# A change to a kernel

A Trainium2 kernel in raw Bass. Each change is traced through the code before it is run; then its result is given, and at the end why.

## The inputs

From the reference program:

~~~python
D_MODEL = 1024
BATCH = 1
SEQ = 128
DEPTH = 1
DEC_BATCH = 1
DEC_SEQ = 512
PAST_LEN = 128
GRID_W = 64
N_HEADS = 8
N_KV_HEADS = 2
GROUP = N_HEADS // N_KV_HEADS
HEAD_DIM = 64
ATTN_WIDTH = N_HEADS * HEAD_DIM
KV_WIDTH = N_KV_HEADS * HEAD_DIM
WINDOW = 128
BLOCK = 128
ROPE_THETA = 10000.0
AXIS_DIM = HEAD_DIM // 2
AXIS_FREQS = AXIS_DIM // 2
CONV_CH = D_MODEL - ATTN_WIDTH
CONV_K = 31
CONV_PAD = CONV_K // 2
IN_WIDTH = ATTN_WIDTH + 2 * KV_WIDTH + 2 * CONV_CH
MIX_WIDTH = ATTN_WIDTH + CONV_CH
N_KEYS = 128
N_EXPERTS = N_KEYS * N_KEYS
PEER_HEADS = 8
PEER_QDIM = 256
PEER_HALF = PEER_QDIM // 2
PEER_TOPK = 16
PEER_TOKEN_BLOCK = 128
EPS = 1e-6
kernel_name = "hybrid_dit_swa_conformer_peer_step"
_drawn_inputs = setup_inputs
def setup_inputs(seed: int = 0) -> dict:
    key = jax.random.key(seed)
    ks = jax.random.split(key, 24)
    f = jnp.float32
    n = lambda k, shape, s: jax.random.normal(k, shape, f) * s
    return {
        "x_prompt": n(ks[0], (BATCH, SEQ, D_MODEL), 1.0),
        "x_sample": n(ks[1], (DEC_BATCH, DEC_SEQ, D_MODEL), 1.0),
        "cache_k": n(ks[2], (DEC_BATCH, DEPTH, PAST_LEN, N_KV_HEADS, HEAD_DIM), 1.0),
        "cache_v": n(ks[3], (DEC_BATCH, DEPTH, PAST_LEN, N_KV_HEADS, HEAD_DIM), 1.0),
        "c": n(ks[4], (DEC_BATCH, D_MODEL), 1.0),
        "c_ctx": n(ks[5], (D_MODEL,), 1.0),
        "norm1": 1.0 + n(ks[6], (DEPTH, D_MODEL), 0.01),
        "norm2": 1.0 + n(ks[7], (DEPTH, D_MODEL), 0.01),
        "w_ada": n(ks[8], (DEPTH, D_MODEL, 6 * D_MODEL), 0.5 * D_MODEL ** -0.5),
        "b_ada": n(ks[9], (DEPTH, 6 * D_MODEL), 0.02),
        "w_in": n(ks[10], (DEPTH, D_MODEL, IN_WIDTH), D_MODEL ** -0.5),
        "w_out": n(ks[11], (DEPTH, MIX_WIDTH, D_MODEL), MIX_WIDTH ** -0.5),
        "q_norm": 1.0 + n(ks[12], (DEPTH, HEAD_DIM), 0.01),
        "k_norm": 1.0 + n(ks[13], (DEPTH, HEAD_DIM), 0.01),
        "attn_sink": n(ks[14], (DEPTH, N_HEADS), 0.5),
        "conv_dw": n(ks[15], (DEPTH, CONV_K, CONV_CH), CONV_K ** -0.5),
        "conv_dw_b": n(ks[16], (DEPTH, CONV_CH), 0.02),
        "conv_ln_g": 1.0 + n(ks[17], (DEPTH, CONV_CH), 0.01),
        "conv_ln_b": n(ks[18], (DEPTH, CONV_CH), 0.02),
        "conv_pw": n(ks[19], (DEPTH, CONV_CH, CONV_CH), CONV_CH ** -0.5),
        "peer_wq": n(ks[20], (DEPTH, D_MODEL, PEER_HEADS * PEER_QDIM), D_MODEL ** -0.5),
        "peer_keys": n(ks[21], (DEPTH, PEER_HEADS, 2, N_KEYS, PEER_HALF), PEER_HALF ** -0.5),
        "peer_u": n(ks[22], (DEPTH, N_EXPERTS, D_MODEL), D_MODEL ** -0.5),
        "peer_v": n(ks[23], (DEPTH, N_EXPERTS, D_MODEL), 1.0),
    }
def setup_inputs(seed=0):
    import zlib
    import numpy as np
    out = dict(_drawn_inputs(seed))
    spreads = {}
    factors = {'cache_k': 3.197,
     'cache_v': 11.356,
     'norm1': 5.718,
     'norm2': 11.131,
     'q_norm': 8.0,
     'k_norm': 5.518,
     'attn_sink': 8.0,
     'conv_dw_b': 4.348,
     'conv_ln_g': 36.58,
     'conv_ln_b': 17.754}
    for name, (base, spread) in spreads.items():
        noise = np.random.default_rng([zlib.crc32(name.encode()), seed]).standard_normal(out[name].shape)
        drawn = base * np.exp(spread * noise) if base else spread * noise
        out[name] = __import__('jax').numpy.asarray(drawn.astype(out[name].dtype))
    for name, factor in factors.items():
        out[name] = (out[name] * factor).astype(out[name].dtype)
    return out
~~~

## The kernel

This version passes the check below. Parts that the changes do not touch are left out, as marked.

~~~python
from contextlib import ExitStack
import concourse.bass as bass
from concourse import mybir
F32 = mybir.dt.float32
F32R = mybir.dt.float32r
BF16 = mybir.dt.bfloat16
U32 = mybir.dt.uint32
ACT = mybir.ActivationFunctionType
ALU = mybir.AluOpType
AX_X = mybir.AxisListType.X
P = 128
D = 1024
# ... lines 13 to 15 left out
TILES = N // P
TP = TILES - 1
ORDER = (4, 3, 2, 1, 0)
N_GATHER = 2
N_DENSE = TILES - N_GATHER
ND = N_DENSE * P
HEADS, KV, HD = 8, 2, 64
# ... lines 23 to 28 left out
PH = 8
SB = 2 * PH
TOP = 16
SLOTS = PH * TOP
# ... lines 33 to 37 left out
CAND = sum(n * w for _, n, w in RUNS)
EARLY = TOP // 2
# ... lines 40 to 42 left out
N_EARLY = sum(n * (w1 - w0) for _, n, w0, w1 in EARLY_RUNS)
def rank_ranges():
    starts = {i: sum(TOP // (r + 1) for r in range(i)) for i in range(TOP)}
    at = [starts[i] + j for i0, n, w0, w1 in ID_RUNS for i in range(i0, i0 + n) for j in range(w0, w1)]
    rank = [(i + 1) * (j + 1) for i0, n, w0, w1 in ID_RUNS for i in range(i0, i0 + n) for j in range(w0, w1)]
    assert sorted(at) == list(range(CAND)) and all((r <= EARLY) == (k < N_EARLY) for k, r in enumerate(rank))
# ... lines 49 to 62 left out
QK_BLOCK = [b for b, (kind, _) in enumerate(IN_KINDS) if kind in "kq"]
# ... lines 64 to 69 left out
def in_block(b):
    return IN_SEQ[b] if b < 2 else N_LEAD + b - 2 + ADA_H * sum(len(MID_HALVES.get(a, ())) for a in range(b))
# ... lines 72 to 80 left out
C_END = C_AT + CAND
COLS = 32
M_SH1, M_SC1, M_G1, M_SH2, M_SC2, M_G2 = (8 * i for i in range(6))
GSTEPS = SLOTS // 16
NUMBER_STEPS = 2 + len(ID_RUNS)
HEAD_STEPS = 2 * 5 * TILES + len(RUNS) + 5 * TILES + 2
TOP_STEPS = 2 * 5 * TILES + len(RUNS) + 4 * TILES
N_SUMMED = TILES - N_GATHER
GR = 4
GB = 16
JB = 8
STEPS = KEYS // JB
# ... lines 93 to 98 stand in the diff
        if t == TP:
            spans, m0 = [(0, True, TP, 1)], 2
        elif t == 0:
            spans, m0 = [(0, True, 0, 2), (2, False, 0, 1)], 2
        elif t == T_L // P - 1:
            spans, m0 = [(0, False, 0, 1), (1, True, t - 1, 2)], 0
        else:
            spans, m0 = [(0, True, t - 1, 3), (3, False, 0, 1)], 1
        units.append((t, pair, spans, m0, sum(s[3] for s in spans)))
    return units
UNITS = attention_units()
N_UNITS = len(UNITS)
SQ_UNIT = 6
TAP_OPS = TAPS + 1
def build(nc, x_in, wblk, vecs, consts, kctx, vctx, keys, table, ublk, vtab, y_out, o_k, o_v):
    ctx = ExitStack()
    with ctx:
        def sb(name, shape, dt=F32):
            return ctx.enter_context(nc.sbuf_tensor(name, shape, dt))
        def sem(name):
            return ctx.enter_context(nc.semaphore(name))
# ... lines 120 to 127 left out
        idxu = sb("idxu", [P, TILES, SLOTS], U32)
        gw = sb("gw", [P, TILES, SLOTS])
        ef = sb("ef", [P, TILES, SLOTS])
        h2tok = sb("h2tok", [P, N_GATHER, D])
        bestf = sb("bestf", [P, TILES, 2, TOP])
        top = sb("top", [P, TILES, TOP])
        topi = sb("topi", [P, TILES, TOP], U32)
        topf = sb("topf", [P, TILES, TOP], BF16)
        den = sb("den", [P, TILES * PH])
        rr = sb("rr", [P, QK, KV * TILES])
        mx, nm, sd, rs, es, rd = (sb(n, [P, 3, 4]) for n in ("mx", "nm", "sd", "rs", "es", "rd"))
        ixr = sb("ixr", [P, 2, 8], U32)
# ... lines 140 to 177 left out
        best, besti = view(21504, TILES, 2, TOP), view(21664, TILES, 2, TOP).bitcast(U32)
        scr = view(25344, 2, TILES, P)
        best_less = view(19776, TILES)
        hit_early, hit_late = view(13824, TILES, N_EARLY, EARLY), view(14624, TILES, CAND, EARLY)
        place_early, place_late = (view(c0, TILES * EARLY * n // 2).bitcast(BF16).rearrange("p (t n k) -> p t n k", t=TILES, n=n)
                                   for c0, n in ((22784, N_EARLY), (23184, CAND)))
        half_early, half_late = view(22784, TILES, EARLY, N_EARLY // 2), view(23184, TILES, EARLY, CAND // 2)
        cand, cand2, eid = view(17824, TILES, CAND), view(18080, TILES, CAND), view(35456, TILES, CAND)
        last_early, last_late = view(35712, N_GATHER, N_EARLY, EARLY), view(36032, N_GATHER, CAND, EARLY)
        half_last_early, half_last_late = view(37312, N_GATHER, EARLY, N_EARLY // 2), view(37472, N_GATHER, EARLY, CAND // 2)
        ex = view(18608, TILES, PH, TOP)
        count = view(19248, CAND * EARLY // 2).bitcast(BF16).rearrange("p (n k) -> p n k", n=CAND)
# ... lines 190 to 194 left out
        uraw, vraw = view(5120, 2, 2, DC, P), view(19456, 2, 2, D)
        rows = view(11264, GR, 2 * D)
# ... lines 197 to 201 left out
        whi, uhi, vhi = split("whi", 0, [P, 2, ND]), split("uhi", 768, [P, 2, DC, P]), split("vhi", 3072, [P, 2, D])
        ulo, vlo, wlo = split("ulo", 5120, [P, 4, DC, P]), split("vlo", 19456, [P, 4, D]), split("wlo", 36864, [P, 4, ND])
# ... lines 204 to 207 left out
        psum = ctx.enter_context(nc.psum_tensor("psum", [P, 8, 512], F32))
        def bank(b, n=1):
            return psum[:, b:b + n, :].rearrange("p a n -> p (a n)")
        ld_vec = sem("ld_vec"); ld_x = sem("ld_x"); ld_con = sem("ld_con"); ld_sel = sem("ld_sel"); ld_key = sem("ld_key"); cond_zero = sem("cond_zero"); ones_set = sem("ones_set"); cond_set = sem("cond_set")
        mod_set = sem("mod_set"); row_copied = sem("row_copied"); ada_tp = sem("ada_tp"); blk_done = sem("blk_done")
        squares = sem("squares"); sums = sem("sums"); sums_read = sem("sums_read"); inverse = sem("inverse"); root = sem("root"); piled = sem("piled"); x_squared = sem("x_squared")
        scaled = sem("scaled"); h_ready = sem("h_ready"); lin_act = sem("lin_act"); lin_dve = sem("lin_dve"); spread = sem("spread")
        znorm = sem("znorm"); rd_set = sem("rd_set"); root_summed = sem("root_summed"); root_inverse = sem("root_inverse"); rooted = sem("rooted"); rot_done = sem("rot_done"); rot_read = sem("rot_read"); qk_ready = sem("qk_ready"); sc_done = sem("sc_done")
        sc_read = sem("sc_read"); mx_ready = sem("mx_ready"); ex_done = sem("ex_done"); p_ready = sem("p_ready"); tp_done = sem("tp_done")
        tp_read = sem("tp_read"); pv_done = sem("pv_done"); attn_ready = sem("attn_ready"); conv_step = sem("conv_step")
        centred = sem("centred"); yscaled = sem("yscaled"); y_ready = sem("y_ready"); sk_done = sem("sk_done"); sk_read = sem("sk_read")
# ... lines 219 to 225 stand in the diff
        whi_set = sem("whi_set"); wlo_set = sem("wlo_set"); out_done = sem("out_done"); row_used = sem("row_used")
        ix_copied = sem("ix_copied"); dots = sem("dots"); gelued = sem("gelued"); coef = sem("coef");
        summed = sem("summed"); evacuated = sem("evacuated"); fin_tp = sem("fin_tp"); fin_read = sem("fin_read"); stored = sem("stored")
        kv_stored = sem("kv_stored")
        lead_in = [sem(f"lead_in{i}") for i in range(N_LEAD)]
        ring_in = [sem(f"ring_in{i}") for i in range(RING)]
        u_in, v_in, g_in, g_out = ([sem(f"{n}{i}") for i in range(2)] for n in ("u_in", "v_in", "g_in", "g_out"))
        row_in = [sem(f"row_in{i}") for i in range(GR)]
        block = ctx.enter_context(nc.Block())
        def V(col, n=1):
            return vec[:, col:col + n]
        ident = con[:, C_ID:C_ID + P]
        lin, stat = (bank(0, 2), bank(2, 2)), bank(4, 2)
        def g_group(b):
            per = P // TG
            return ORDER[N_GATHER + b // per] * per + b % per
# ... lines 242 to 247 stand in the diff
        @block.sync
        def _(sp):
            def load(blk, n):
                def one(j, i=None):
                    at = blk + j
                    src = wblk[at] if i is None else wblk[bass.ds(i * RING + at, 1)].rearrange("a p c n -> (a p) c n")
                    sp.wait_ge(blk_done, at - RING + 1 if i is None else i * RING + (at - RING + 1))
                    sp.dma_start(ring[:, at % RING], src).then_inc(ring_in[at % RING], 16)
                whole = n // RING
                with sp.Fori(0, whole) as i:
                    for j in range(RING):
# ... lines 259 to 276 left out
            def u_pair(b, r):
                sp.dma_start(uraw[:, b].rearrange("p two c n -> p (two c n)"), ublk[r].rearrange("a p n -> (a p) n")).then_inc(u_in[b], 16)
# ... lines 279 to 282 left out
            def block(r):
                return slice(r, r + 1) if isinstance(r, int) else bass.ds(r, 1)
# ... lines 285 to 303 left out
            for b in range(2):
                u_pair(b, slice(b, b + 1))
# ... lines 306 to 311 left out
            v_pair(0, slice(0, 1))
            sp.wait_ge(g_out[1], 16 * (NG // 2 - 1))
            sp.wait_ge(g_first, 16)
            weights_quad(0, slice(0, 1))
            v_pair(1, slice(1, 2))
            weights_quad(1, slice(1, 2))
# ... lines 318 to 324 left out
            for k in range(TILES):
                t = ORDER[k]
# ... lines 327 to 330 left out
        def _(pe):
# ... lines 332 to 427 left out
            for b, (kind, _) in enumerate(IN_KINDS):
                if b < 2:
                    continue
# ... lines 431 to 445 left out
                else:
                    for c in range(DC):
# ... lines 448 to 450 left out
                        if c == 2 and b in TURN_IN:
                            rotate(TURN_IN[b], sum(at < b for at in MID_TURN))
# ... lines 453 to 458 left out
                if b in MID_TURN:
                    pe.wait_ge(row_copied, GROUPS1 + MID_TURN[b] + 1)
                    pe.wait_ge(mod_set, GROUPS1 + MID_TURN[b])
                    rots = sum(at <= b for at in TURN_IN)
# ... lines 463 to 465 left out
                for j, i in enumerate(MID_HALVES.get(b, ())):
# ... lines 467 to 471 left out
            def score(un):
# ... lines 473 to 475 left out
                for cc in range(2):
# ... lines 477 to 479 left out
                    for at, own, t0, m in spans:
                        for g in range(KV):
                            part = slice(HD * g, HD * g + HD)
                            kt = z[part, 0, t0 * P:(t0 + m) * P] if own else kc[part, :]
                            last = pe.matmul(psum[:, 4 + 2 * cc + g, at * P:(at + m) * P], z[part, 1 + 2 * pair + cc, t * P:(t + 1) * P], kt,
# ... lines 485 to 549 left out
            def out_block(j):
                pe.wait_ge(out_lo, j + 1)
                pe.wait_ge(lin_dve, max(j - 1, 0) + 1)
                for c in range(DC):
                    for k, (w, m) in enumerate(((ohi[:, j % 2], mhi), (ohi[:, j % 2], mlo), (olo[:, j % 2], mhi))):
                        for part in range(2):
                            last = pe.matmul(lin[j % 2][:, 512 * part:512 * part + half_cols], w[:, c, :], m[:, c, half_cols * part:half_cols * (part + 1)],
# ... lines 557 to 578 left out
            def key_scores(b, i=None):
# ... lines 580 to 586 left out
                kt = keyT[:, b, :] if i is None else keyT[:, bass.ds(i * RING + b, 1), :].rearrange("p a n -> p (a n)")
                for k, t in enumerate(ORDER):
# ... lines 589 to 602 left out
            for k in range(N_GATHER):
                t = ORDER[k]
                for half in range(2):
                    for c in range(4):
                        last = pe.transpose(psum[:, 2 * k + half, c * P:(c + 1) * P], h[:, 4 * half + c, t * P:(t + 1) * P], ident)
# ... lines 608 to 610 left out
                ada(S_ADA3 + ADA_G * g, 4 + g)
            pe.wait_ge(row_copied, GROUPS1 + (N_ADA2 + N_ADA3) // ADA_G)
            for g in range(N_ADA3 // ADA_G):
                last = ada_turn(modrow[2][:, g], 6, g)
            last.then_inc(ada_tp, 1)
            pe.wait_ge(h2_tok, 2 * N_GATHER)
            for k in range(N_DENSE):
                pe.wait_ge(picked, 1)
                pe.wait_ge(dense_looked, 2 * (k + 1))
                pe.wait_ge(slot_summed, 1 + N_SUMMED * (PH - 1))
                pe.transpose(psum[:, k, 0:P], ef[:, N_GATHER + k, :], ident)
                pe.transpose(psum[:, k, P:2 * P], gw[:, N_GATHER + k, :], ident).then_inc(by_slot, 1)
# ... lines 623 to 629 stand in the diff
                    pe.wait_ge(g_laid, b - 3)
                for m in range(4):
                    last = pe.matmul(psum[:, 4 + b % 4, m * P:(m + 1) * P], hot_a[:, b % 4, m, :], hot_b[:, b % 4, m, :], start=True, stop=True)
                last.then_inc(g_made, 1)
                if b == ND // 8:
                    pe.wait_ge(slot_set, N_DENSE)
                    pe.wait_ge(hsplit, 2)
                    pe.wait_ge(ulo_set, 2)
                if b >= ND // 8:
                    n, c, k = early[b - ND // 8]
                    w, m = ((uhi[:, n], hhi), (uhi[:, n], hlo), (ulo[:, n], hhi))[k]
                    last = pe.matmul(psum[:, n, 0:ND], w[:, c, :], m[:, c, :], start=(c == 0 and k == 0), stop=(c == DC - 1 and k == 2))
                    if c == DC - 1 and k == 2:
                        last.then_inc(act_done, 1)
            def activations(n, jj):
                b = jj % 2
                pe.wait_ge(uhi_set, n + 1)
                pe.wait_ge(ulo_set, n + 1)
                pe.wait_ge(gel_set, n - 1)
                m_ = 0
                for c in range(DC):
                    for w, m in ((uhi[:, b], hhi), (uhi[:, b], hlo), (ulo[:, jj % 4], hhi)):
# ... lines 652 to 654 left out
            def outputs(n, jj, start, stop):
# ... lines 656 to 658 left out
                for t in range(N_DENSE):
                    part = slice(t * P, (t + 1) * P)
                    for half in range(2):
                        cols = slice(512 * half, 512 * (half + 1))
                        for k, (w, m) in enumerate(((whi[:, b], vhi[:, b]), (whi[:, b], vlo[:, r]), (wlo[:, r], vhi[:, b]))):
                            last = pe.matmul(psum[:, 2 + 2 * t + half, :], w[:, part], m[:, cols], start=start and k == 0, stop=stop and k == 2)
# ... lines 665 to 676 left out
            for k in range(TILES):
                if k < N_GATHER:
                    pe.wait_ge(summed, k + 1)
                else:
                    pe.wait_ge(evacuated, k - N_GATHER + 1)
                for half in range(2):
                    if k:
                        pe.wait_ge(fin_read, DC * (k - 1) + 4 * half + 4)
                    for c in range(4):
                        last = pe.transpose(psum[:, half, c * P:(c + 1) * P], final_src(k)[:, (4 * half + c) * P:(4 * half + c + 1) * P], ident)
                    last.then_inc(fin_tp, 1)
        @block.scalar
        def _(act):
            def add_shift(half, col, chunks=range(DC)):
                for c in chunks:
                    act.wait_ge(scaled, DC * half + c + 1)
# ... lines 693 to 714 left out
            for b, (kind, c) in enumerate(IN_KINDS):
# ... lines 716 to 719 left out
                elif kind in "kq":
# ... lines 721 to 738 left out
                for c, at in enumerate((5, 8, 9, 11, 12)):
# ... lines 740 to 789 left out
            for b in range(N_PW):
                act.wait_ge(blk_done, S_PW + b + 1)
                act.copy(mhi[:, QC + b], lin[b % 2][:, 0:N]).then_inc(mix_hi, 1)
                act.sem_inc(lin_act, 1)
# ... lines 794 to 822 left out
            def weights_of(head):
# ... lines 824 to 826 left out
                for t in range(TILES):
                    last = act.activation(ex[:, t, head, :], top[:, t, :], ACT.Exp, bias=best_less[:, t:t + 1],
                                          accum_out=den[:, t * PH + head:t * PH + head + 1])
                last.then_inc(exped, 1)
            def sum_slots(head, tiles):
                for k in tiles:
                    t = N_GATHER + k
                    act.wait_ge(valued, head * TILES + k + 1)
                    for pick in range(TOP):
                        at = head * TOP + pick
                        src = hit_early[:, t, :, pick] if pick < EARLY else hit_late[:, t, :, pick - EARLY]
                        last = act.activation(src, src, ACT.Copy, accum_out=ef[:, t, at:at + 1])
                    last.then_inc(slot_summed, 1)
            act.sem_inc(slot_summed, 1)
            for b in range(2, 5):
                query(b)
            for head in range(PH - 2):
# ... lines 844 to 849 left out
            for k in range(N_GATHER):
                for half in range(2):
                    act.wait_ge(h2_tp, 2 * k + half + 1)
                    act.copy(h2tok[:, k, 512 * half:512 * (half + 1)], psum[:, 2 * k + half, :]).then_inc(h2_tok, 1)
            sum_slots(PH - 3, range(2, N_SUMMED))
            weights_of(PH - 2)
            sum_slots(PH - 2, range(N_SUMMED))
            copy_rows(S_ADA3 + ADA_G, modrow[2][:, 0], 4)
            weights_of(PH - 1)
            copy_rows(S_ADA3 + 2 * ADA_G, modrow[2][:, 1], 5)
            def u_lead(n, jj, first=False):
# ... lines 861 to 863 left out
                act.copy(uhi[:, jj % 2], uraw[:, jj // 2 % 2, jj % 2]).then_inc(uhi_set, 1)
# ... lines 865 to 867 left out
            for k in range(N_DENSE):
                t = ORDER[N_GATHER + k]
                act.wait_ge(by_slot, k + 1)
                act.copy(eT[:, t * P:(t + 1) * P], psum[:, k, 0:P]).then_inc(slot_number, 1)
                act.copy(gT[:, t * P:(t + 1) * P], psum[:, k, P:2 * P])
                act.activation(gnT[:, t * P:(t + 1) * P], psum[:, k, P:2 * P], ACT.Copy, scale=-1.0).then_inc(slot_set, 1)
            def distance(b):
                if b % (P // 4) == 0:
                    act.wait_ge(halves_set, b * 4 // P + 1)
# ... lines 877 to 885 left out
            act.wait_ge(slot_set, N_DENSE)
# ... lines 887 to 913 left out
            def coefficients(n, jj, static=False):
                for e in range(2):
# ... lines 916 to 919 left out
                    g_col = slice(2 * n + e, 2 * n + e + 1) if static else bass.ds(2 * n + e, 1)
# ... lines 921 to 946 left out
            for t in range(N_DENSE):
                k = N_GATHER + t
                act.wait_ge(out_done, KEYS)
                act.wait_ge(summed, N_GATHER)
                act.copy(final_src(k), bank(2 + 2 * ORDER[k], 2)).then_inc(evacuated, 1)
        @block.vector
        def _(v):
            steps = [0]
            def step(ins):
                steps[0] += 1
                return ins.then_inc(dve_step, 1)
            def settle():
                v.wait_ge(dve_step, steps[0])
            def read_mod(k, b, n, col):
                v.wait_ge(ada_tp, GROUPS1 - 1 + k)
                bias = V(V_BADA + col, n).unsqueeze(2).broadcast_to([P, n, 2])
                v.tensor_tensor(mod[:, col:col + n, :], psum[:, b, 0:2 * n].rearrange("p (c k) -> p c k", k=2), bias, ALU.add).then_inc(mod_set, 1)
                v.wait_ge(mod_set, GROUPS1 - 1 + k)
            def norm_gain(half, scale_col, norm_col):
                for k in range(2):
                    step(v.scalar_tensor_tensor(out=gain[:, half, k, :], in0=mod[:, scale_col:scale_col + DC, k], scalar=1.0,
                                                in1=V(norm_col, DC), op0=ALU.add, op1=ALU.mult))
                settle()
            def inverse_mean(k, r, src, width):
                v.wait_ge(sums, k)
                v.tensor_scalar(r, src, 1.0 / width, EPS, ALU.mult, ALU.add).then_inc(sums_read, 1)
                v.wait_ge(sums_read, k)
                v.reciprocal(r, r).then_inc(inverse, 1)
            def read_pair(g):
                v.wait_ge(ada_tp, g + 1)
                pair = slice(2 * g, 2 * g + 2)
                bias = V(V_BADA, 2 * DC).rearrange("p (s c) -> p s c", s=2)[:, :, pair].unsqueeze(3).broadcast_to([P, 2, 2, 2])
                v.tensor_tensor(mod[:, 0:2 * DC, :].rearrange("p (s c) k -> p s c k", s=2)[:, :, pair, :],
                                psum[:, TURN_BANK[g], 2 * ADA_G * g:2 * ADA_G * (g + 1)].rearrange("p (s c k) -> p s c k", s=2, c=2), bias, ALU.add).then_inc(mod_set, 1)
                v.wait_ge(mod_set, g + 1)
                step(v.scalar_tensor_tensor(out=gain[:, 0, :, pair], in0=mod[:, M_SC1 + 2 * g:M_SC1 + 2 * g + 2, :].rearrange("p c k -> p k c"), scalar=1.0,
                                            in1=V(V_NORM1 + 2 * g, 2).unsqueeze(1).broadcast_to([P, 2, 2]), op0=ALU.add, op1=ALU.mult))
                settle()
            def rms_scale(half, root_k, chunks=range(DC)):
                v.wait_ge(root, root_k)
                for c in chunks:
                    v.scalar_tensor_tensor(out=h[:, c, 0:T_L], in0=x[:, c, 0:T_L], scalar=gain[:, half, 0, c:c + 1], in1=rb[:, 0:T_L],
                                           op0=ALU.mult, op1=ALU.mult)
                    v.scalar_tensor_tensor(out=h[:, c, T_L:N], in0=x[:, c, T_L:N], scalar=gain[:, half, 1, c:c + 1], in1=rb[:, T_L:N],
                                           op0=ALU.mult, op1=ALU.mult).then_inc(scaled, 1)
            def taps(c, k0, k1):
                for k in range(k0, k1):
                    src, dst = gl[:, c, k:k + NY], rb if k % 2 else y[:, c, :]
                    w = V(V_CW + TAPS * c + k)
                    if k == 0:
                        ins = v.tensor_scalar(dst, src, w, V(V_CB + c), ALU.mult, ALU.add)
                    elif k == 1:
                        v.wait_ge(conv_step, TAP_OPS * c)
                        ins = v.tensor_scalar(dst, src, w, None, ALU.mult)
                    else:
                        v.wait_ge(conv_step, TAP_OPS * c + k - 1)
                        ins = v.scalar_tensor_tensor(out=dst, in0=src, scalar=w, in1=dst, op0=ALU.mult, op1=ALU.add)
                    ins.then_inc(conv_step, 1)
                if k1 == TAPS:
                    v.wait_ge(conv_step, TAP_OPS * c + TAPS)
                    v.tensor_tensor(y[:, c, :], y[:, c, :], rb, ALU.add).then_inc(conv_step, 1)
            def gate(c, ready):
                v.wait_ge(lin_act, ready)
                step(v.tensor_tensor(gl[:, c, PAD:PAD + T_L], ga[:, c], gg[:, c], ALU.mult))
                step(v.tensor_tensor(gl[:, c, 2 * PAD + T_L:GLW - PAD], gap[:, c], ggp[:, c], ALU.mult))
                settle()
            v.sem_inc(lin_dve, 1)
            v.wait_ge(ld_vec, 16)
            v.wait_ge(ld_x, 16)
            for k in range(2):
                v.wait_ge(x_squared, 2 * k + 2)
                v.tensor_tensor(h[:, 4 * k:4 * k + 2, :], h[:, 4 * k:4 * k + 2, :], h[:, 4 * k + 2:4 * k + 4, :], ALU.add).then_inc(squares, 1)
# ... lines 1019 to 1025 left out
            step(v.memset(gl[:, :, 0:PAD], 0.0))
            step(v.memset(gl[:, :, PAD + T_L:2 * PAD + T_L], 0.0))
            step(v.memset(gl[:, :, GLW - PAD:], 0.0))
            def inverse_root(c):
                v.wait_ge(root_summed, c + 1)
                at = 2 * P + KV * TILES * c
                step(v.tensor_scalar(rr[:, c, :], psum[:, 5, at:at + KV * TILES], 1.0 / HD, EPS, ALU.mult, ALU.add))
                settle()
                v.reciprocal(rr[:, c, :], rr[:, c, :]).then_inc(root_inverse, 1)
            def unit_root(c):
# ... lines 1036 to 1041 left out
                step(v.tensor_tensor(rope[:, c % 2, 0, :], z[:, c, 0:T_L], con[:, C_COS:C_COS + T_L], ALU.mult))
            def place_turn(c):
                v.wait_ge(rot_done, c + 1)
                v.tensor_tensor(rope[:, c % 2, 1, :], psum[:, 6, :], con[:, C_SIN:C_SIN + T_L], ALU.mult).then_inc(rot_read, 1)
                settle()
                v.wait_ge(rot_read, c + 1)
                v.tensor_tensor(z[:, c, 0:T_L], rope[:, c % 2, 0, :], rope[:, c % 2, 1, :], ALU.add).then_inc(qk_ready, 1)
# ... lines 1049 to 1080 left out
            def mask_and_max(un):
# ... lines 1082 to 1087 left out
                for j in range(4):
                    v.wait_ge(sc_done, 2 * un + j // 2 + 1)
                    v.tensor_tensor_reduce(out=sm[b][:, j, 0:w], in0=psum[:, 4 + j, 0:w], in1=con[:, C_MASK + m0 * P:C_MASK + m0 * P + w], scale=SCALE,
                                           scalar=sink[:, j:j + 1], op0=ALU.add, op1=ALU.max, accum_out=mx[:, b, j:j + 1]).then_inc(sc_read, 1)
                v.wait_ge(sc_read, 4 * un + 4)
                step(v.tensor_scalar(nm[:, b, :], mx[:, b, :], -1.0, None, ALU.mult))
                v.tensor_tensor(sd[:, b, :], sink, mx[:, b, :], ALU.subtract).then_inc(mx_ready, 1)
            def reciprocals(un):
                b = un % 3
                v.wait_ge(ex_done, un + 1)
                step(v.tensor_tensor(rd[:, b, :], rs[:, b, :], es[:, b, :], ALU.add))
                settle()
                step(v.reciprocal(rd[:, b, :], rd[:, b, :]))
                settle()
# ... lines 1102 to 1110 left out
            for un in range(N_UNITS):
# ... lines 1112 to 1115 left out
                if un < 2:
                    v.wait_ge(sums_read, 2)
                    v.wait_ge(conv_step, CC * TAP_OPS)
                    for c in range(2 * un, 2 * un + 2):
                        v.tensor_tensor(y[:, c, :], y[:, c, :], rb, ALU.subtract).then_inc(centred, 1)
                if un == SQ_UNIT - 3:
                    v.wait_ge(centred, CC)
                    step(v.tensor_tensor(ysq, y, y, ALU.mult))
                if un == SQ_UNIT - 2:
                    settle()
                    step(v.tensor_tensor(ysq[:, 0:2], ysq[:, 0:2], ysq[:, 2:4], ALU.add))
                if un == SQ_UNIT - 1:
                    settle()
                    v.tensor_tensor(ysq[:, 0], ysq[:, 0], ysq[:, 1], ALU.add).then_inc(squares, 1)
# ... lines 1130 to 1137 left out
            def out_rest(j):
                v.wait_ge(out_hi, j + 1)
                v.tensor_tensor(olo[:, j % 2], ring[:, (S_OUT + j) % RING], ohi[:, j % 2].bitcast(F32), ALU.subtract).then_inc(out_lo, 1)
            for c in range(DC):
                v.wait_ge(mix_hi, c + 1)
                src = mix[:, c] if c < QC else lin[c % 2][:, 0:N]
                v.tensor_tensor(mlo[:, c], src, mhi[:, c].bitcast(F32), ALU.subtract).then_inc(mix_lo, 1)
                if QC + 1 <= c <= QC + 2:
                    out_rest(c - QC - 1)
            for j in range(N_OUT):
                v.wait_ge(blk_done, S_OUT + j + 1)
                for c0, c1, at, k in ((0, N // 2, 0, 0), (N // 2, T_L, 512, 0), (T_L, N, 512 + T_L - N // 2, 1)):
                    last = v.scalar_tensor_tensor(out=x[:, j, c0:c1], in0=lin[j % 2][:, at:at + c1 - c0], scalar=mod[:, M_G1 + j, k:k + 1], in1=x[:, j, c0:c1],
                                                  op0=ALU.mult, op1=ALU.add)
# ... lines 1152 to 1156 left out
                if j >= 2:
# ... lines 1158 to 1160 left out
                    v.tensor_tensor(h[:, 0, :], h[:, 0, :], h[:, j - 1, :], ALU.add).then_inc(piled, 1)
# ... lines 1162 to 1170 left out
            def hold():
                v.sem_inc(paced, 1)
            def early_numbers(i):
                v.wait_ge(folded_early, i)
                v.tensor_reduce(ef[:, 0:N_GATHER, bass.ds((i - 1) * TOP, EARLY)], half_early[:, 0:N_GATHER], AX_X, ALU.add).then_inc(looked, 1)
            def late_numbers(i):
                v.wait_ge(folded, i * N_GATHER)
                v.tensor_reduce(ef[:, 0:N_GATHER, bass.ds((i - 1) * TOP + EARLY, EARLY)], half_late[:, 0:N_GATHER], AX_X, ALU.add).then_inc(looked, 1)
            def search(i, first):
# ... lines 1180 to 1186 left out
                def ranked_pair(best8, next8, index8, index_next8, src, rest, read=None):
# ... lines 1188 to 1202 left out
                    if read is None:
                        own(TILES)
                        tk(v.tensor_copy(topf[:, :, 0:EARLY], topi[:, :, 0:EARLY]))
# ... lines 1206 to 1210 left out
                for s_ in range(2):
# ... lines 1212 to 1217 left out
                    ranked_pair(lambda t: best[:, t, s_, 0:8], lambda t: best[:, t, s_, 8:16], lambda t: besti[:, t, s_, 0:8], lambda t: besti[:, t, s_, 8:16],
                                sc, lambda t: scr[:, s_, t, :], lambda: v.sem_inc(sk_read, 1))
                own(TILES)
                at = 0
                for i0, rows_, w in RUNS:
                    shape = [P, TILES, rows_, w]
                    tk(v.tensor_tensor(cand[:, :, at:at + rows_ * w].rearrange("p h (r w) -> p h r w", r=rows_),
                                       best[:, :, 0, i0:i0 + rows_].unsqueeze(3).broadcast_to(shape),
                                       best[:, :, 1, 0:w].unsqueeze(2).broadcast_to(shape), ALU.add))
# ... lines 1227 to 1231 left out
                v.sem_inc(ranked, 1)
                ranked_pair(lambda t: top[:, t, 0:8], lambda t: top[:, t, 8:16], lambda t: topi[:, t, 0:8], lambda t: topi[:, t, 8:16],
                            lambda t: cand[:, t, :], lambda t: cand2[:, t, :])
                def place_of(place, n, k0):
                    each = [P, TILES, n, EARLY]
                    v.tensor_tensor(place, count[:, 0:n].unsqueeze(1).broadcast_to(each), topf[:, :, k0:k0 + EARLY].unsqueeze(2).broadcast_to(each),
                                    ALU.is_equal).then_inc(found, 1)
                if not first:
                    v.wait_ge(valued, i * TILES)
                    v.wait_ge(looked, i * 2 - 1)
# ... lines 1242 to 1244 left out
                tk(v.tensor_copy(topf[:, :, EARLY:TOP], topi[:, :, EARLY:TOP]))
                if not first:
                    late_numbers(i)
                    v.wait_ge(looked, i * 2)
                own()
                place_of(place_late, CAND, EARLY)
                assert k[0] == HEAD_STEPS
            v.tensor_copy(count, con[:, C_AT:C_AT + CAND].unsqueeze(2).broadcast_to([P, CAND, EARLY])).then_inc(topk_step, 1)
            search(0, True)
            with v.Fori(1, PH) as i:
                search(i, False)
            def tried_numbers(k):
                t = N_GATHER + k
                for hit, place, n in ((hit_early, place_early, N_EARLY), (hit_late, place_late, CAND)):
                    v.tensor_tensor(hit[:, t], place[:, t], eid[:, t, 0:n].unsqueeze(2).broadcast_to([P, n, EARLY]), ALU.mult).then_inc(tried, 1)
            def dense_numbers(k):
                t = N_GATHER + k
                for part, hit in enumerate((hit_early, hit_late)):
                    at = (PH - 1) * TOP + EARLY * part
                    v.wait_ge(tried, 2 * k + part + 1)
                    v.tensor_reduce(ef[:, t, at:at + EARLY], hit[:, t].rearrange("p n k -> p k n"), AX_X, ALU.add).then_inc(dense_looked, 1)
            def u_rest(n, jj):
                v.wait_ge(uhi_set, n + 1)
                v.tensor_tensor(ulo[:, jj % 4], uraw[:, jj // 2 % 2, jj % 2], uhi[:, jj % 2].bitcast(F32), ALU.subtract).then_inc(ulo_set, 1)
            exh = ex.rearrange("p t h k -> p (t h) k")
            v.wait_ge(found, 2 * PH)
            v.wait_ge(number_step, PH * NUMBER_STEPS)
            v.wait_ge(looked, 2 * (PH - 1))
            v.wait_ge(slot_summed, 1 + N_SUMMED * (PH - 1))
            tried_numbers(0)
            v.wait_ge(exped, PH)
            step(v.reciprocal(den[:], den[:]))
            dense_numbers(0)
            tried_numbers(1)
            settle()
            v.tensor_tensor(gw[:].rearrange("p t (h k) -> p (t h) k", h=PH), exh, den[:].unsqueeze(2).broadcast_to([P, TILES * PH, TOP]), ALU.mult)\
                .then_inc(picked, 1)
            dense_numbers(1)
# ... lines 1283 to 1299 stand in the diff
                        v.wait_ge(g_made, b - 3)
                    for m in range(3):
                        col = token_of(b) + m
                        v.tensor_scalar(hot_b[:, b % 4, m, :], con[:, C_IOTA:C_IOTA + KEYS], e2T[:, col:col + 1], gT[:, col:col + 1],
                                        ALU.is_equal, ALU.mult)
                    m0 = hot_a_split(b)
# ... lines 1306 to 1322 stand in the diff
                v.wait_ge(w_set, n + 1)
                v.tensor_tensor(wlo[:, jj % 4, :], wgt[:, jj % 4, :], whi[:, jj % 2, :].bitcast(F32), ALU.subtract).then_inc(wlo_set, 1)
            def v_rest(n, jj):
                v.wait_ge(vhi_set, n + 1)
                v.tensor_tensor(vlo[:, jj % 4, :], vraw[:, jj // 2 % 2, jj % 2, :], vhi[:, jj % 2, :].bitcast(F32), ALU.subtract).then_inc(vlo_set, 1)
            def weigh(n, jj):
                v.wait_ge(gel_set, n + 1)
                v.wait_ge(g_in[jj // QUAD], 2 * n - 2 * jj + 16)
                m = jj % QUAD
                wb = wgt[:, jj % 4, :].rearrange("p (g t) -> p g t", t=TG)
                v.tensor_tensor(wb, wb, gin[:, jj // QUAD, :, m * TG:(m + 1) * TG], ALU.mult).then_inc(w_set, 1)
            def dot(n, jj, k, e):
                sl = 2 * jj + e
                v.wait_ge(row_in[sl % GR], 8 * n - 8 * (jj % (GR // 2)) + 16)
                v.scalar_tensor_tensor(out=rows[:, sl % GR, 0:D], in0=rows[:, sl % GR, 0:D], scalar=1.0, in1=h2tok[:, k, :],
                                       op0=ALU.mult, op1=ALU.mult, accum_out=av[:, sl:sl + 1]).then_inc(dots, 1)
            def add_row(n, jj, k, e, first=False, fresh=False):
                sl = 2 * jj + e
                v.wait_ge(coef, 2 * n + (e + 1))
                if fresh:
                    v.tensor_scalar(accs[k][:, e, :], rows[:, sl % GR, D:2 * D], cf[:, sl:sl + 1], None, ALU.mult).then_inc(row_used, 1)
                    return
                if not first:
                    v.wait_ge(row_used, 2 * n + e)
                v.scalar_tensor_tensor(out=accs[k][:, e, :], in0=rows[:, sl % GR, D:2 * D], scalar=cf[:, sl:sl + 1], in1=accs[k][:, e, :],
                                       op0=ALU.mult, op1=ALU.add).then_inc(row_used, 1)
            def expert_step(i, k, first=False, last=False, fresh=False):
                for jj in range(JB):
                    n = i * JB + jj
                    v_rest(n, jj)
                    if not (last and jj == JB - 1 or first and jj == 0):
                        u_rest(n + 1, (jj + 1) % JB)
# ... lines 1355 to 1362 left out
            for k in range(N_GATHER):
# ... lines 1364 to 1368 left out
            expert_step(STEPS - 1, N_GATHER - 1, False, True)
            v.wait_ge(row_used, N_GATHER * SLOTS)
            for k in range(N_GATHER):
                v.tensor_tensor(accs[k][:, 0, :], accs[k][:, 0, :], accs[k][:, 1, :], ALU.add).then_inc(summed, 1)
            for k in range(TILES):
                t = ORDER[k]
                for c in range(DC):
# ... lines 1376 to 1378 left out
                    v.scalar_tensor_tensor(out=xc, in0=psum[:, c // 4, (c % 4) * P:(c % 4 + 1) * P], scalar=mod[:, M_G2 + c, int(t == TP):int(t == TP) + 1],
                                           in1=xc, op0=ALU.mult, op1=ALU.add).then_inc(fin_read, 1)
        @block.gpsimd
        def _(pool):
            pool.memset(scond[:], 0.0).then_inc(cond_zero, 1)
            pool.memset(ones[:], 1.0).then_inc(ones_set, 1)
            def look_up(i, order, hit_early, hit_late, half_early, half_late):
                pool.wait_ge(ranked, i + 1)
                pool.sem_inc(paced_pool, 1)
                pool.tensor_copy(bestf[:], besti).then_inc(number_step, 1)
                pool.wait_ge(number_step, i * NUMBER_STEPS + 1)
                pool.sem_inc(paced_pool, 1)
# ... lines 1391 to 1393 left out
                for i0, rows_, w0, w1 in ID_RUNS:
                    w = w1 - w0
                    shape = [P, TILES, rows_, w]
                    pool.tensor_tensor(eid[:, :, at:at + rows_ * w].rearrange("p h (r w) -> p h r w", r=rows_),
                                       bestf[:, :, 0, i0:i0 + rows_].unsqueeze(3).broadcast_to(shape),
                                       bestf[:, :, 1, w0:w1].unsqueeze(2).broadcast_to(shape), ALU.add).then_inc(number_step, 1)
# ... lines 1400 to 1402 left out
                if len(order) > N_GATHER:
                    pool.wait_ge(slot_summed, i * N_SUMMED + 1)
                part = slice(0, len(order))
                each = [P, len(order), N_EARLY, EARLY]
                pool.tensor_tensor(hit_early[:, part], place_early[:, part], eid[:, part, 0:N_EARLY].unsqueeze(3).broadcast_to(each), ALU.mult).then_inc(valued_early, 1)
                for k, t in enumerate(order):
                    pool.tensor_tensor(hit_late[:, t], place_late[:, t], eid[:, t, :].unsqueeze(2).broadcast_to([P, CAND, EARLY]), ALU.mult).then_inc(valued, 1)
                    if t < N_GATHER:
                        pool.wait_ge(valued, i * TILES + (k + 1))
                        pool.tensor_tensor(half_late[:, t].rearrange("p k n -> p n k"), hit_late[:, t, 0:CAND // 2], hit_late[:, t, CAND // 2:CAND], ALU.add).then_inc(folded, 1)
                pool.wait_ge(valued_early, i + 1)
                pool.tensor_tensor(half_early[:, 0:N_GATHER].rearrange("p t k n -> p t n k"), hit_early[:, 0:N_GATHER, 0:N_EARLY // 2],
                                   hit_early[:, 0:N_GATHER, N_EARLY // 2:], ALU.add).then_inc(folded_early, 1)
            pool.wait_ge(hsplit, 1)
            pool.tensor_tensor(hlo[:], h[:, :, 0:ND], hhi[:].bitcast(F32), ALU.subtract).then_inc(hsplit, 1)
# ... lines 1418 to 1425 stand in the diff
                    pool.tensor_copy(ixr[:, half, :], idxf[:, 2 * n:2 * n + 8] if static else idxf[:, bass.ds(2 * n, 8)]).then_inc(ix_copied, 1)
# ... lines 1427 to 1437 stand in the diff
            pool.wait_ge(h2_tok, 2 * N_GATHER)
# ... lines 1439 to 1449 stand in the diff
                    last.then_inc(hot_a_set, 1)
            for n in range(2, JB + 1):
                fetch_pair(n, n, n // 4 + 1, True)
            with pool.Fori(1, STEPS - 1) as i:
                for jj in range(JB):
                    fetch_pair(i * JB + (jj + 1), jj + 1, i * 2 + ((jj + 1) // 4 + 1))
            for jj in range(JB - 1):
                n = KEYS - JB + jj + 1
                fetch_pair(n, jj + 1, n // 4 + 1, True)
    return nc
def constants():
    import numpy as np
# ... lines 1462 to 1488 left out
def kernel(x_prompt, x_sample, cache_k, cache_v, c, c_ctx, norm1, norm2, w_ada, b_ada, w_in, w_out, q_norm, k_norm, attn_sink,
# ... lines 1490 to 1534 left out
    ins = {
# ... lines 1536 to 1542 left out
        "table": np.concatenate([np.asarray(peer_u[0]), np.asarray(peer_v[0])], axis=1),
# ... lines 1544 to 1557 left out
~~~

## The check

Each version is built for the chip and then run in the instruction-level simulator with its race detector on. The run must end, and the outputs must be finite and agree with the reference within bounds. A version can fail by a data race, a semaphore race, a deadlock, NaN or inf, wrong values, a read of memory that it has not written, or a refusal by the build. The simulator fills memory that was never written with NaN and refuses most reads of bytes that still belong to an earlier tile.

## Change 1, to the kernel above

~~~diff
--- before.py
+++ after.py
@@ -93,6 +93,7 @@
 TG = 32
 NG = ND // TG
 QUAD = 4
+FETCH_FROM, FETCH_STEP = 2 * P // 4, P // 4 // GR
 def attention_units():
     units = []
     for t, pair in ((TP, 0), (0, 0), (TP, 1), (0, 1), *((t, pair) for t in range(1, T_L // P) for pair in range(QC // 2))):
@@ -219,7 +220,7 @@
         slot_summed = sem("slot_summed"); less_set = sem("less_set"); exped = sem("exped"); picked = sem("picked"); found = sem("found"); looked = sem("looked")
         ranked = sem("ranked"); folded = sem("folded"); number_step = sem("number_step"); valued = sem("valued"); valued_early = sem("valued_early"); folded_early = sem("folded_early"); h2_tp = sem("h2_tp"); xg_ready = sem("xg_ready"); shift_laid = sem("shift_laid"); q_scaled = sem("q_scaled"); q_shift = sem("q_shift"); mix_hi = sem("mix_hi"); mix_lo = sem("mix_lo"); out_hi = sem("out_hi"); out_lo = sem("out_lo")
         h2_tok = sem("h2_tok"); dve_step = sem("dve_step"); topk_step = sem("topk_step"); paced = sem("paced")
-        paced_pool = sem("paced_pool"); by_slot = sem("by_slot"); slot_number = sem("slot_number"); slot_set = sem("slot_set"); tried = sem("tried"); dense_looked = sem("dense_looked"); halves_set = sem("halves_set")
+        paced_pool = sem("paced_pool"); by_slot = sem("by_slot"); slot_number = sem("slot_number"); slot_set = sem("slot_set"); tried = sem("tried"); dense_looked = sem("dense_looked"); halves_set = sem("halves_set"); row_numbers_set = sem("row_numbers_set")
         hot_a_set = sem("hot_a_set"); hot_b_set = sem("hot_b_set"); hot_c_set = sem("hot_c_set"); away_set = sem("away_set")
         g_made = sem("g_made"); g_first = sem("g_first"); g_laid = sem("g_laid"); hsplit = sem("hsplit"); uhi_set = sem("uhi_set"); ulo_set = sem("ulo_set")
         vhi_set = sem("vhi_set"); vlo_set = sem("vlo_set"); act_done = sem("act_done"); gel_set = sem("gel_set"); w_set = sem("w_set")
@@ -242,6 +243,8 @@
         def token_of(b):
             return g_group(b * 4 // TG) * TG + b * 4 % TG
         def hot_a_split(b):
+            if b >= FETCH_FROM and b % FETCH_STEP == 0:
+                return 0
             return 1 if b % 4 == 3 else 2
         def final_src(k):
             return accs[k][:, 0, :] if k < N_GATHER else rows[:, k - N_GATHER, 0:D]
@@ -623,7 +626,7 @@
             pe.wait_ge(mod_set, GROUPS1 + 1 + N_MID)
             early = [(n, c, k) for n in range(2) for c in range(DC) for k in range(3)]
             for b in range(ND // 4):
-                pe.wait_ge(hot_a_set, b + 1)
+                pe.wait_ge(hot_a_set, sum(hot_a_split(n) > 0 for n in range(b + 1)))
                 pe.wait_ge(hot_b_set, b + 1)
                 pe.wait_ge(hot_c_set, b + 1)
                 if b >= 4:
@@ -1283,17 +1286,34 @@
             tried_numbers(2)
             read_mod(2 + N_MID, 6, N_ADA3, M_G2)
             dense_numbers(2)
-            for k in range(N_DENSE):
+            def split_number(k):
                 t = ORDER[N_GATHER + k]
                 part = slice(t * P, (t + 1) * P)
                 v.wait_ge(slot_number, k + 1)
                 step(v.tensor_scalar(e1u[:, part], eT[:, part], 7, None, ALU.logical_shift_right))
                 step(v.tensor_scalar(e2u[:, part], eT[:, part], KEYS - 1, None, ALU.bitwise_and))
+            def number_halves(k):
+                t = ORDER[N_GATHER + k]
+                part = slice(t * P, (t + 1) * P)
                 settle()
                 step(v.tensor_copy(e1T[:, part], e1u[:, part]))
                 step(v.tensor_copy(e2T[:, part], e2u[:, part]))
+            def halves_ready():
                 settle()
                 v.sem_inc(halves_set, 1)
+            def late_sums():
+                v.wait_ge(folded_early, PH)
+                v.wait_ge(folded, N_GATHER * PH)
+                for part, half in enumerate((half_last_early, half_last_late)):
+                    at = (PH - 1) * TOP + EARLY * part
+                    v.tensor_reduce(ef[:, 0:N_GATHER, at:at + EARLY], half, AX_X, ALU.add).then_inc(looked, 1)
+            def row_numbers():
+                v.wait_ge(looked, 2 * PH)
+                v.tensor_copy(idxu[:, 0:N_GATHER], ef[:, 0:N_GATHER]).then_inc(row_numbers_set, 1)
+            split_number(0)
+            number_halves(0)
+            halves_ready()
+            for k in range(N_DENSE):
                 v.wait_ge(slot_set, k + 1)
                 for b in range(k * P // 4, (k + 1) * P // 4):
                     if b >= 4:
@@ -1306,17 +1326,18 @@
                     col, wide = token_of(b) + m0, [P, 4 - m0, KEYS]
                     v.tensor_tensor(hot_a[:, b % 4, m0:4, :], con[:, C_IOTA:C_IOTA + KEYS].unsqueeze(1).broadcast_to(wide),
                                     e1T[:, col:col + 4 - m0].unsqueeze(2).broadcast_to(wide), ALU.is_equal).then_inc(hot_b_set, 1)
-                if k == 0:
-                    v.wait_ge(folded_early, PH)
-                    v.wait_ge(folded, N_GATHER * PH)
-                    for part, half in enumerate((half_last_early, half_last_late)):
-                        at = (PH - 1) * TOP + EARLY * part
-                        v.tensor_reduce(ef[:, 0:N_GATHER, at:at + EARLY], half, AX_X, ALU.add).then_inc(looked, 1)
-                    v.wait_ge(looked, 2 * PH)
-                    step(v.tensor_copy(idxu[:, 0:N_GATHER], ef[:, 0:N_GATHER]))
-                    settle()
-                    for n in range(2):
-                        u_rest(n, n)
+                    within = b % (P // 4)
+                    if k + 1 < N_DENSE:
+                        if within == 18:
+                            split_number(k + 1)
+                        elif within == 20:
+                            number_halves(k + 1)
+                        elif within == 22:
+                            halves_ready()
+                    if k == 0 and within == 8:
+                        late_sums()
+                    elif k == 0 and within == 12:
+                        row_numbers()
             v.wait_ge(h2_tok, 2 * N_GATHER)
             def w_rest(n, jj):
                 v.wait_ge(whi_set, n + 1)
@@ -1418,8 +1439,15 @@
             with pool.Fori(0, PH - 1) as i:
                 look_up(i, (*range(N_GATHER, TILES), *range(N_GATHER)), hit_early, hit_late, half_early, half_late)
             look_up(PH - 1, range(N_GATHER), last_early, last_late, half_last_early, half_last_late)
+            for n in range(2):
+                pool.wait_ge(uhi_set, n + 1)
+                pool.tensor_tensor(ulo[:, n], uraw[:, 0, n], uhi[:, n].bitcast(F32), ALU.subtract).then_inc(ulo_set, 1)
             idxf = idxu[:].rearrange("p t s -> p (t s)")
-            def fetch_pair(n, jj, copies, static=False, wait=True):
+            def fetch_row(sl, half, half_col):
+                pool.sem_inc(paced_pool, 1)
+                pool.indirect_dma_start(out=rows[:, sl % GR, :], out_offset=None, in_=table,
+                                        in_offset=bass.IndirectOffsetOnAxis(ap=ixr[:, half, half_col:half_col + 1], axis=0)).then_inc(row_in[sl % GR], 16)
+            def fetch_pair(n, jj, copies, static=False):
                 q_ = jj % JB
                 half = q_ // 4
                 if q_ % 4 == 0:
@@ -1427,11 +1455,8 @@
                     pool.wait_ge(ix_copied, copies)
                 for e in range(2):
                     sl = 2 * q_ + e
-                    if wait:
-                        pool.wait_ge(row_used, 2 * n + (e + 1 - GR))
-                    pool.sem_inc(paced_pool, 1)
-                    pool.indirect_dma_start(out=rows[:, sl % GR, :], out_offset=None, in_=table,
-                                            in_offset=bass.IndirectOffsetOnAxis(ap=ixr[:, half, sl % 8:sl % 8 + 1], axis=0)).then_inc(row_in[sl % GR], 16)
+                    pool.wait_ge(row_used, 2 * n + (e + 1 - GR))
+                    fetch_row(sl, half, sl % 8)
             pool.wait_ge(row_copied, (N_ADA1 + N_ADA2 + N_ADA3) // ADA_G)
             pool.wait_ge(ada_tp, GROUPS1 + 1 + N_MID)
             pool.wait_ge(hsplit, 2)
@@ -1439,11 +1464,15 @@
             for k in range(N_DENSE):
                 pool.wait_ge(halves_set, k + 1)
                 if k == N_DENSE - 1:
-                    for n in range(2):
-                        fetch_pair(n, n, 1, True, False)
+                    pool.wait_ge(row_numbers_set, 1)
+                    pool.tensor_copy(ixr[:, 0, :], idxf[:, 0:8]).then_inc(ix_copied, 1)
+                    pool.wait_ge(ix_copied, 1)
                 for b in range(k * P // 4, (k + 1) * P // 4):
                     if b >= 4:
                         pool.wait_ge(g_made, b - 3)
+                    if not hot_a_split(b):
+                        fetch_row((b - FETCH_FROM) // FETCH_STEP, 0, (b - FETCH_FROM) // FETCH_STEP)
+                        continue
                     col = token_of(b)
                     for m in range(hot_a_split(b)):
                         last = pool.tensor_scalar(hot_a[:, b % 4, m, :], con[:, C_IOTA:C_IOTA + KEYS], e1T[:, col + m:col + m + 1], None, ALU.is_equal)
~~~

### Trace

1. Hunks in order.
 - Constants: FETCH_FROM = 2*128//4 = 64 and FETCH_STEP = 128//4//4 = 8.
 - Semaphores: `row_numbers_set` is added.
 - `hot_a_split` returns 0 for b = 64, 72, 80, 88.
 - PE: the `hot_a_set` threshold becomes a count of blocks with a non-zero split.
 - Vector: the number split for tile k+1 moves into tile k's block loop. The last `ef` sums and the `idxu` copy move to b = 8 and b = 12. `u_rest(0)` and `u_rest(1)` disappear.
 - Pool: two `ulo` subtractions are added after the last `look_up`. `fetch_row` is factored out and the `wait` argument goes. The first index copy is written out, and four row fetches replace Pool's `hot_a` work in four blocks.

2. Is the `hot_a_set` count consistent? Pool reaches `last.then_inc(hot_a_set, 1)` only when the split is non-zero, since the fetch branch ends in `continue`. PE at b=0 waits for 1, at b=63 for 64, at b=64 for 64 again, at b=65 for 65, at b=71 for 71, at b=72 for 71 and at b=95 for 92. Pool's total is 96-4 = 92, so the counts meet exactly.

3. In a skipped block, who writes `hot_a` columns m=0 and m=1? Vector has `m0 = hot_a_split(b)` = 0, so `wide` is [P, 4, KEYS], `hot_a[:, b % 4, 0:4]` is written whole and `hot_b_set` is incremented. PE waits `hot_b_set` b+1 before its four matmuls.
 - Slot 0 at b=64 was last read by PE at b=60. Vector waits `g_made` >= 61 before writing, so PE's read of Pool's b=60 bytes is over.
 - Pool returns to slot 0 at b=68 after `g_made` >= 65, and PE made that increment after waiting for Vector's `hot_b_set`. Vector's write, PE's read and Pool's next write form a chain through semaphores.

4. Can Vector's moved split deadlock or read early? `split_number(1)` at b=18 waits `slot_number` >= 2. ACT makes all three `eT` copies in one loop, before `act.wait_ge(slot_set, N_DENSE)` in its block phase. Those copies need `by_slot`, which needs `dense_looked` up to 6, and `dense_numbers(2)` comes before `split_number(0)`. Nothing in that chain needs a block.
 - At within = 20 `number_halves` begins with `settle()`, so e1u and e2u have completed before being read. At within = 22 `halves_ready` settles again and then increments `halves_set`.
 - The Trainium skill's Vector engine page warns that the DRAIN after every Vector op does not protect a same-engine read-after-write. Here a `dve_step` wait stands between each pair, including before e2T is used as a scalar at b=32.
 - Column ranges are distinct: tiles 2, 1, 0 for k = 0, 1, 2. Writing tile 1's columns while Pool and ACT read tile 2's touches different bytes.
 - `k + 1 < N_DENSE` stops after k=1, so `halves_set` ends at 3, the most that Pool and ACT ask for.

5. Are `late_sums` and `row_numbers` ordered? `late_sums` waits `folded_early` 8 and `folded` 16. Pool issues these in its eight `look_up` calls, two `folded` per call, all before any hot block. Vector at b=8 has already needed `g_made` >= 5, which needs Pool past them, so no cycle arises.
 - `looked` gets 2 per head for i = 1..7, that is 14, and 2 more here: 16 = 2*PH. `row_numbers` waits for 16 before reading `ef`.
 - `half_last_early` and `half_last_late` lie at 37312 to 37872, inside the wlo range starting at 36864. Reading them sooner than before can only widen the gap to later writers.
 - The `ef` write covers tiles 0:2 while PE's transposes read tiles 2 to 4, so there is no overlap.

6. Does Pool read `idxu` safely? Pool at k=2 waits `row_numbers_set` >= 1, incremented by the copy instruction itself. It then copies `idxf[:, 0:8]` into `ixr[:, 0]` and waits `ix_copied` 1 before the first DMA. The removed `step`/`settle` pair guarded no Vector reader. `fetch_pair(2)` to `fetch_pair(3)` use q_ = 2, 3, so no second copy occurs. At n=4 the threshold is 2 and half 1 is filled, so the count goes on unbroken.

7. Do the four fetches match the old ones? (b-64)//8 gives 0, 1, 2, 3, hence `rows[0..3]`, `ixr[:, 0, 0..3]` and `row_in[0..3]`, each incremented once by 16. The old static calls produced sl = 0..3 with the same columns. `dot` for n=0 and n=1 waits 16 on each, and n=2's fetch waits `row_used` 1, the reuse rule `2*n + (e+1-GR)`.
 - `rows` covers 11264 to 19456, over hit_early (13824), hit_late (14624), cand, ex (18608) and count. Are those dead? Pool is past `halves_set` 3. That stands after `split_number(2)`, which needed `slot_number` 3, so `by_slot` 3, so `dense_looked` 6. `gw` precedes it too, because `picked` gates those transposes. Every printed reader has finished, and the fetches are later than before.

8. The riskiest piece is the `ulo` move. ulo sits at 5120 with 4*8*128 columns, and uraw sits at 5120 with the same extent. `ulo[:, n]` for n = 0, 1 coincides with `uraw[:, 0, n]`, so the subtraction appears to be in place; `split` itself is left out.
 - Pool waits `uhi_set` n+1. ACT's copy reads that uraw half and increments on completion, so the DMA has landed, ACT's read is over and uhi is written.
 - SBUF operands with an fp32 view of uhi are the same form as Pool's `hlo` subtraction, and nothing here is in PSUM, which Pool cannot touch.

9. Can Pool's new wait hang? Pool now blocks on `uhi_set` 2 before any hot block. Were ACT to issue `u_lead(0)` or `u_lead(1)` after its distance blocks, PE would never receive `hot_a` and the engines would stop. The calls are in omitted lines. What is printed: `u_lead(n, jj, first=False)` is defined just before the `by_slot` copy loop, with three omitted lines (865 to 867) between, where lead calls for n = 0 and 1 would fit. sync issues `u_pair` for b = 0, 1 before waiting on `g_out`, so the load itself does not need finished G blocks by any printed wait. ACT's earlier work (`weights_of`, `sum_slots(PH - 2)`, `copy_rows`) depends on Pool's heads up to 6 only, which are done. This remains a residual doubt, not a finding.

10. Is `ulo_set` now racy with two incrementing engines? Pool makes counts 1 and 2. Vector's first is `u_rest(2)` in `expert_step`, since `first and jj == 0` skips n=1. That comes after Vector's b=95, which needs `g_made` 92. PE passed `ulo_set` >= 2 at b=48 before making it, so no Vector increment can meet that wait, and later thresholds count in order.
 - Reuse of `uhi[:, 0]` by n=2: the guard in `u_lead` is not printed. PE's act_done for n=0 follows its `ulo_set` 2 wait, so a guard on act_done covers Pool's read too.

11. Remaining places. `hot_c_set` on ACT does not involve the split in any printed line. The one extra semaphore stays far below 256 by the printed names, where 256 is the count on the core, of which some are reserved. The `wait=False` callers are gone and every remaining `fetch_pair` has n >= 2, giving thresholds from 1 upward.

12. Weighing: the counts, slot reuse, index chain and row aliasing all close by printed lines. The riskiest new access is Pool's in-place `ulo` write, closed by `pool.wait_ge(uhi_set, n + 1)`. The one possible failure is a hang if ACT leads u too late, and the printed layout speaks against it. The forecast is a pass.

Verdict before the run: it passes the check (chance of passing: 86 in 100).

### Result

The version passed the check. It also gave the right result on a Trainium2 chip.

## Why change 1 passed

A near version failed with a semaphore race:

~~~text
SemaphoreRace: Pool (I-9151) increments semaphore 180:hot_a_set from 72 to 73 and is not ordered after PE (I-2951)'s wait for it >= 70, which can be met by Pool (I-9140) (incremented it to 70) and also by this update: on hardware the wait may pass after either.
~~~

From that version to this one:

~~~diff
--- before.py
+++ after.py
@@ -627,5 +627,5 @@
             early = [(n, c, k) for n in range(2) for c in range(DC) for k in range(3)]
             for b in range(ND // 4):
-                pe.wait_ge(hot_a_set, b + 1)
+                pe.wait_ge(hot_a_set, sum(hot_a_split(n) > 0 for n in range(b + 1)))
                 pe.wait_ge(hot_b_set, b + 1)
                 pe.wait_ge(hot_c_set, b + 1)
@@ -1473,5 +1473,4 @@
                     if not hot_a_split(b):
                         fetch_row((b - FETCH_FROM) // FETCH_STEP, 0, (b - FETCH_FROM) // FETCH_STEP)
-                        pool.sem_inc(hot_a_set, 1)
                         continue
                     col = token_of(b)
~~~

The easiest place to break was the count for blocks 64, 72, 80 and 88, where Pool only fetches a row. Pool raises `hot_a_set` only by `last.then_inc(hot_a_set, 1)`, attached to its last `tensor_scalar`, and PE waits for `sum(hot_a_split(n) > 0 for n in range(b + 1))`. Every increment then means a finished write.

The near version kept `pe.wait_ge(hot_a_set, b + 1)` and filled the gap with a bare `pool.sem_inc(hot_a_set, 1)`. The message shows it: the step from 72 to 73 is block 72's, and PE's wait for 70 is block 69's. At block 72 Pool has only waited `g_made` >= 69, which shows block 68 made. So with 69 increments landed (68 finished writes and block 64's bare one), block 72's bare increment could supply the 70th while Pool's `hot_a` columns for block 69 are unfinished. The rule that decides it is the message's, that a wait may be met by either update. The PSUM page supplies the mechanism: a sequencer-only increment waits for dispatch, not completion. That the bare `sem_inc` is such an instruction is likely, not printed.

Columns 0 and 1 of a fetch block are covered by Vector, whose `m0` is 0, and PE's `hot_b_set` wait orders them.

The trace in hindsight. Step 2 decided it. It recounted thresholds 64, 64, 65, 71, 71 and 92 correctly and tied the increment to the non-fetch branch, but did not say why an increment attached to the compute instruction matters. 

Step 9 rested on left-out lines for when ACT fills `uhi`; the pass settles that no hang occurs. Step 8 (`split`) and step 10 (the guard in `u_lead`) also rested on unprinted lines; the check reported no race there. Step 11's "stays far below 256" is a guess, since the semaphore total is not printed; the build accepted it.

To carry over. When some loop trips stop producing, check that the consumer's threshold counts only real productions, and that no bare sequencer increment stands in for a missing one while earlier compute on that engine, whose own increments of that semaphore the wait counts, may be unfinished.
